# A change to a kernel

A Trainium2 kernel in raw Bass for eight cores. Each change is traced through the code before it is run; then its result is given, and at the end why.

## The inputs

From the reference program:

~~~python
D_MODEL = 1024
BATCH = 8
SEQ = 2048
DEPTH = 1
DEC_BATCH = 128
DEC_SEQ = 1
PAST_LEN = 16384
PAGE_SIZE = 128
N_META = 16
POOL_WINDOWS = (2, 4, 8, 16)
N_POOL_GROUPS = len(POOL_WINDOWS)
POOL_WIDTH = D_MODEL // 2
POOL_GC = POOL_WIDTH // N_POOL_GROUPS
POOL_OUT_GC = D_MODEL // N_POOL_GROUPS
POOL_BUF = max(POOL_WINDOWS) - 1
CONV_WIDTH = D_MODEL // 2
CONV_W = 3
D_FF = 2816
EPS = 1e-6
IN_SIZES = (POOL_WIDTH, CONV_WIDTH, CONV_WIDTH, CONV_WIDTH, D_MODEL, D_MODEL)
IN_SPLITS = tuple(int(s) for s in np.cumsum(IN_SIZES)[:-1])
IN_TOTAL = int(sum(IN_SIZES))
kernel_name = "pool_shortconv_gated_hybrid_step"
def setup_inputs(seed: int = 0) -> dict:
    key = jax.random.key(seed)
    ks = jax.random.split(key, 20)
    f32 = jnp.float32
    nrm = lambda k, shape, s: jax.random.normal(k, shape, f32) * s
    return {
        "x_prompt": nrm(ks[0], (BATCH, SEQ, D_MODEL), 1.0),
        "x_sample": nrm(ks[1], (DEC_BATCH, DEC_SEQ, D_MODEL), 1.0),
        "state_pool": nrm(ks[2], (DEPTH, DEC_BATCH, POOL_BUF, POOL_WIDTH), 1.0),
        "state_conv": nrm(ks[3], (DEPTH, DEC_BATCH, CONV_W - 1, CONV_WIDTH), 1.0),
        "state_ffn": nrm(ks[4], (DEPTH, DEC_BATCH, CONV_W - 1, 2 * D_FF), 1.0),
        "meta_tokens": nrm(ks[5], (N_META, D_MODEL), 1.0),
        "w_in": nrm(ks[6], (DEPTH, D_MODEL, IN_TOTAL), D_MODEL ** -0.5),
        "w_pool": nrm(ks[7], (DEPTH, N_POOL_GROUPS, POOL_GC, POOL_OUT_GC), POOL_GC ** -0.5),
        "pool_scale": 1.0 + nrm(ks[8], (DEPTH, D_MODEL), 0.05),
        "w_conv": nrm(ks[9], (DEPTH, CONV_W, CONV_WIDTH), CONV_W ** -0.5),
        "w_conv_out": nrm(ks[10], (DEPTH, CONV_WIDTH, D_MODEL), CONV_WIDTH ** -0.5),
        "w_o": nrm(ks[11], (DEPTH, D_MODEL, D_MODEL), D_MODEL ** -0.5),
        "w_up": nrm(ks[12], (DEPTH, D_MODEL, 2 * D_FF), D_MODEL ** -0.5),
        "w_ffn_conv": nrm(ks[13], (DEPTH, CONV_W, 2 * D_FF), CONV_W ** -0.5),
        "w_down": nrm(ks[14], (DEPTH, D_FF, D_MODEL), D_FF ** -0.5),
        "g_pre_mix": 1.0 + nrm(ks[15], (DEPTH, D_MODEL), 0.05),
        "g_post_mix": 1.0 + nrm(ks[16], (DEPTH, D_MODEL), 0.05),
        "g_pre_ffn": 1.0 + nrm(ks[17], (DEPTH, D_MODEL), 0.05),
        "g_post_ffn": 1.0 + nrm(ks[18], (DEPTH, D_MODEL), 0.05),
    }
~~~

## The kernel

This version passes the check below. Parts that the changes do not touch are left out, as marked.

~~~python
from contextlib import ExitStack
import numpy as np
import concourse.bass as bass
import concourse.mybir as mybir
from concourse.bass_utils import run_bass_kernel_spmd
F32 = mybir.dt.float32
BF16 = mybir.dt.bfloat16
AF = mybir.ActivationFunctionType
ALU = mybir.AluOpType
AX = mybir.AxisListType
NCORES = 8
NS = 16
D = 1024
# ... lines 14 to 20 left out
OA = (0, 512, 904, 1296, 1688)
NTA = 5
L = NTA - 1
# ... lines 24 to 27 left out
OB = (0, 448, 912, 1360, 1808)
NTB = 5
LB = NTB - 1
# ... lines 31 to 34 left out
NBL = TB_N[-1]
# ... lines 36 to 46 left out
F_OF = {x: i for i, x in enumerate(FSEQ)}
# ... lines 48 to 53 left out
VSUM = {4: ((1, 0), (1, 1), ALU.add), 3: ((0, 0), (0, 1), ALU.add), 2: ((0, 0), (1, 1), ALU.add),
# ... lines 55 to 74 left out
def downs(t, j):
    return [i for i, x in enumerate(WD.get(t, ())) if x == j]
# ... lines 77 to 79 left out
    def done(self, *key):
        n = len(self.now)
        assert key not in self.now, key
        self.now[key] = n
        return self.sems[n % len(self.sems)], self.step
    def at(self, *key):
        n = 0 if self.numbers is None else self.numbers[key]
        return self.sems[n % len(self.sems)], self.step * (n // len(self.sems) + 1)
# ... lines 88 to 98 left out
    def wait_ge(self, sem, n):
        if self.seen.get(id(sem), 0) < n:
            self.e.wait_ge(sem, n)
            self.seen[id(sem)] = n
def program(nc, numbers):
    stack = ExitStack()
    counts = {}
    def count(name, n=1, step=1):
        sems = [stack.enter_context(nc.semaphore(name + (str(i) if n > 1 else ""))) for i in range(n)]
        counts[name] = Count(sems, step, numbers and numbers[name])
        return counts[name]
    def din(name, shape):
        return nc.dram_tensor(name, list(shape), F32, kind="ExternalInput").ap()
    def dout(name, shape):
        return nc.dram_tensor(name, list(shape), F32, kind="ExternalOutput").ap()
# ... lines 114 to 134 left out
    xtok = nc.dram_tensor("xtok", [NBL, D], F32).ap()
# ... lines 136 to 172 left out
    def per_tile(n, bf16, offs):
        return [Buf(o, n, TA[t], bf16) for t, o in enumerate(offs)]
# ... lines 175 to 217 left out
    BW = KC * 64
# ... lines 219 to 225 left out
    WQ = {(4, 1): Buf(W0, 4, HW, True), (0, 0): Buf(W0 + 2 * DW, 4, HW, True),
          (4, 0): Buf(W0 + 16 * BW + 1024, 4, HW, True), (0, 1): Buf(W_DN[2].off, 4, HW, True)}
    bl = Alloc(ring.o)
    TB = [bl(2, NB)]
    Y = bl(KC, NB)
    bl = Alloc(GT[4].end)
    h2a = bl(KC, TB_N[0] + 8, True)
    assert Y.end <= h2a.off and h2a.end <= POOLB.off
    STG = Buf(bl.o, 1, 200)
    assert STG.end <= POOLB.off
    TB.append(bl(2, NB))
    g0 = bl(FC, TB_N[0], True)
    assert h2a.off >= GT[4].end and g0.end <= U.off, (h2a.off, g0.end)
    bl = Alloc(U.off + BW * NMID)
    g1 = bl(FC, NB, True)
    YSQ = bl(4, NB, True)
    TB.append(Buf(SD.off + NMX, 2, NB))
    SA = Buf(XSQ2[4].end - FH * NB // 4, FH, NB // 2, True)
    XTR = [(Buf(R[4].end, 8, 192), 0), (XB, 6)]
    assert XTR[0][0].end <= XSQ2[4].end and YSQ.end <= R[4].end and YSQ.off >= R[4].off + 4 * NA
    WST = [Buf(Y.off + HW // 2 * i, 1, HW, True) for i in range(5)], [Buf(R[4].end + 384 * i, 1, 768, True) for i in range(4)]
    assert WST[0][4].end <= Y.end and WST[1][3].end <= SA.end and Y.end <= GT[4].end
    SB5 = Buf(W_DN[3].off, FH, NB // 2, True)
    assert SB5.end <= W_DN[3].end
    bl = Alloc(XSQ2[4].end)
    h2b = bl(KC, NB + 8, True)
    PRE = Buf(h2b.off + 800, 44, NS)
    PREW = Buf(ST_CONV.off - 44 * NS, 44, NS)
    H2, G = [h2a, h2b], [g0, g1]
    ST_FFN = Buf(h2b.off, 44, 2 * NS)
    assert ST_FFN.end <= PREW.off and PRE.end <= h2b.end <= ST_CONV.off
    TAIL = Buf(h2b.off, 1, 44 * 18)
    assert XSQ2[0].end <= ST_CONV.off
    bl = Alloc(U.off)
    X3 = [Buf(W0 + 4 * DW, 4, TB_N[3]), bl(4, TB_N[3])]
    assert X3[0].end <= W0 + 16 * BW
    G4B = bl(1, D)
    XTOK = [bl(1, D), Buf(W0 + 16 * BW, 1, D)]
    YTOK = [bl(1, D), bl(1, D)]
    JUNK = bl(1, 512, True)
    assert bl.o <= U.off + BW * NMID
    HSB = Buf(ST_CONV.off - 180, 1, 180)
    HS = HSB.ap[:, 0, 0:176].rearrange("p (j h c) -> p j h c", h=2, c=2)
    assert h2b.end <= HSB.off
    def cc(col, n=1):
        return CST[:, col:col + n]
    mm_f, mm_g, mm_p, mm_c, mm_o = count("mm_f"), count("mm_g"), count("mm_p"), count("mm_c"), count("mm_o")
    mm_s, mm_u, mm_d, mm_l = count("mm_s"), count("mm_u"), count("mm_d"), count("mm_l")
    ac_sq, ac_rs, ac_v, ac_u, ac_raw = count("ac_sq"), count("ac_rs"), count("ac_v"), count("ac_u"), count("ac_raw")
    ac_cv, ac_halo, ac_sig, ac_o, ac_xq = count("ac_cv"), count("ac_halo"), count("ac_sig"), count("ac_o"), count("ac_xq")
    ac_hl, ac_hs, ac_t0, ac_silu = count("ac_hl"), count("ac_hs"), count("ac_t0"), count("ac_silu")
    ac_tail, ac_y, ac_yq, ac_end = count("ac_tail"), count("ac_y"), count("ac_yq"), count("ac_end")
    dv_eps, dv_raw, dv_h, dv_v, dv_c = count("dv_eps"), count("dv_raw"), count("dv_h"), count("dv_v"), count("dv_c")
    dv_u, dv_b, dv_cv, dv_pt, dv_pd = count("dv_u"), count("dv_b"), count("dv_cv"), count("dv_pt"), count("dv_pd")
    dv_m, dv_tree, dv_red, dv_er, dv_x = count("dv_m"), count("dv_tree"), count("dv_red"), count("dv_er"), count("dv_x")
# ... lines 281 to 287 stand in the diff
        b = banks[key]
        return ps[:, b * 512 + lo:b * 512 + n]
    def sb(n, lo=0):
        return ps[:, 7 * 512 + lo:7 * 512 + n]
    def gap(t, par, half):
        gb, h = G[t % 2], TB_N[t] // 2
        return gb.ap.rearrange("p (i two) n -> p i two n", two=2)[:, :, par, half * h:half * h + h]
    def tset(t, q):
        return TB[(FC * t + q) % 3]
    def ring_of(t, i):
        p, md = STEPS[i]
        return RING.index((t, p, md)) if (t, p, md) in RING else None
    def ring_mm(s):
        t, p, md = RING[s]
        return t, STEPS.index((p, md))
    ENDS = {}
    for _u, _groups in enumerate((((1, 0, 4), (0, 0, 4)), ((1, 0, 4), (0, 0, 2), (0, 2, 4)))):
        for _gi, (_h, _m0, _m1) in enumerate(_groups):
            _ks = [2 * i + (x ^ _h) for x in range(2) for i in range(FH)]
            _cuts = [0, FH, FC]
            if _u == 0 and _gi == 0:
                _ks = list(range(1, 15, 2)) + list(range(0, 16, 2)) + list(range(15, FC))
                _cuts = [0, 7, 15] + list(range(16, FC + 1))
            ENDS[_u, _gi] = (_h, _m0, _m1, _ks, _cuts)
    NG = (2, 3)
    def col(i):
        return RED.ap[:, :, :].rearrange("p a b -> p (a b)")[:, 4 * i:4 * i + 1]
    def four(x, c):
        return x.rearrange("p (h a i c) -> p h a i c", h=2, a=2, c=c)
    SMP = four(YTOK[1].ap[:, 0, 0:704], NS)
    HALVES = ((0, 6), (6, FH))
    ACCS = {"A": ((0, 0, ALU.add), (4, 1, ALU.add)), "B": ((0, 0, ALU.add),), "C": ((0, 0, ALU.add), (4, 0, ALU.add)),
            "D": ((0, 1, ALU.subtract), (4, 1, ALU.subtract)), "E": ((4, 1, ALU.subtract),)}
    PUTS = {"F": ((4, 0, 1.0), (4, 1, -1.0)), "G": ((0, 1, 1.0), (0, 0, -1.0))}
    def ypart(t, i, r2, half):
        md, h = STEPS[i][1], TB_N[t] // 2
        return Y.ap[:, r2 + 2 * md:r2 + 2 * md + 2, half * h:half * h + h]
    def dsrc(t, i):
        return bank(("d", t, i), TB_N[t]).rearrange("p (m c) -> p m c", m=2)
    CVS, CV_OLD = {}, {}
    for _t in range(NTA):
        for _c in range(4):
            CVS[_t, _c] = _c % CV[_t].n
            CV_OLD[_t, _c] = (_t, _c - CV[_t].n) if _c >= CV[_t].n else (_t - 1, 3) if _t > 1 else None
    def pair_before(t, j, n):
        i = FC * t + j - n
        return i // FC, i % FC
    XQ4 = {(0, 6): 0, (0, 9): 1, (0, 12): 2, (0, 13): 3}
    EXP_AT = {(0, 2): ("n1", L), (0, 19): ("n2", L), (2, 18): ("y", 1), (3, 15): ("y", 2)}
    WSC = [((0, HW),)] * 2 + [((0, 768), (768, HW - 768))] * 2
    WS_BUF, WS_OLD, WS_HAD = {}, {}, {}
    for _m in range(4):
        for _v in VSUM:
            for _c in range(len(WSC[_m])):
                _b = _m // 2, len(WS_BUF) % len(WST[_m // 2])
# ... lines 343 to 364 left out
    def tensor(e):
# ... lines 366 to 514 left out
        def down0(s):
# ... lines 516 to 518 left out
            q.wait_ge(*pl_g.at(0, FC - 1))
# ... lines 520 to 523 left out
        def down(t, i):
# ... lines 525 to 534 left out
            if p in "FG":
                q.wait_ge(*pl_g.at(t, FC - 2 if p == "F" else FC - 1))
                x = gap(t, 0, 0) if p == "F" else gap(t, 1, 1)
            else:
                q.wait_ge(*pl_sum.at(t, p, 8))
# ... lines 540 to 544 left out
        def end_group(u, gi):
            t = LB
            h, m0, m1, ks, cuts = ENDS[u, gi]
            take("l", u, gi)
            out = bank(("l", u, gi), 128 * (m1 - m0)).rearrange("p (m c) -> p m c", c=128)
            for a, z in zip(cuts, cuts[1:]):
# ... lines 551 to 554 left out
                q.wait_ge(*pl_g.at(t, max(ks[a:z])))
# ... lines 556 to 565 left out
        for i, (k, m) in enumerate(PARTS0):
# ... lines 567 to 636 left out
        for u in range(2):
            for gi in range(NG[u]):
                end_group(u, gi)
    def scalar(e):
        q = Queue(e)
        def copy(out, in_, scale=None):
            return e.activation(out=out, in_=in_, func=AF.Copy) if scale is None else e.activation(out=out, in_=in_, func=AF.Copy, scale=scale)
# ... lines 644 to 707 left out
        def v(t, c):
# ... lines 709 to 712 left out
            copy(P.ap[:, c, 4 + lo:4 + TA[t]], bank(("f", t, i), TA[t], lo)).then_inc(*ac_v.done(t, c))
        def u(t, c):
# ... lines 715 to 718 left out
            copy(U.ap[:, c, 16:16 + TA[t]], bank(("f", t, i), TA[t])).then_inc(*ac_u.done(t, c))
        def raw1(k):
            copy(RAW[1].ap[:, k, :], X[1].ap[:, k, :], cc(C_G1 + k)).then_inc(*ac_raw.done(k))
        def conv(t, c):
# ... lines 723 to 728 left out
            copy(CV[t].ap[:, s, lo:n], P.ap[:, c, 2 + lo:2 + n], cc(C_WC + c)).then_inc(*ac_cv.done(t, c))
        def halo_p(t, c):
            q.wait_ge(*dv_cv.at(t, c, 2))
            copy(P.ap[:, c, 2:4], P.ap[:, c, TA[t] + 2:TA[t] + 4]).then_inc(*ac_halo.done("p", t, c))
        def halo_u(t, c):
            q.wait_ge(*dv_pd.at(t, c))
            copy(U.ap[:, c, 1:16], U.ap[:, c, TA[t] + 1:TA[t] + 16]).then_inc(*ac_halo.done("u", t, c))
# ... lines 736 to 744 left out
        def wo(t, m):
# ... lines 746 to 757 left out
            copy(R[t].ap[:, m, lo:n], bank(("o", t, m), n, lo), cc(C_G2 + m)).then_inc(*ac_o.done("r", t, m))
# ... lines 759 to 767 left out
        def pieces(t, j):
# ... lines 769 to 771 left out
            return [(h, ps[:, b * 512:b * 512 + 512].unsqueeze(1), HS[:, JORD[j], h:h + 1, :]) for h, b in enumerate((b0, b1))]
        def halo_in(t, j):
            for h, bk, hs in pieces(t, j):
                q.wait_ge(*mm_u.at(t, j, h))
                q.wait_ge(*ac_hs.at(t - 1, j, 1))
                copy(bk[:, :, 0:2], hs).then_inc(*ac_hl.done(t, j, h))
        def halo_keep(t, j):
            n = TB_N[t]
            for h, bk, hs in pieces(t, j):
# ... lines 781 to 785 left out
                copy(hs, bk[:, :, n:n + 2]).then_inc(*ac_hs.done(t, j, h))
        def term0(t, j, h):
# ... lines 788 to 797 left out
            else:
                q.wait_ge(*pl_g.at(*pair_before(t, j, 3)))
            copy(tset(t, j).ap[:, h, 0:n], bank(("u", t, j, h), n), cc(C_WF + h * FC + JORD[j])).then_inc(*ac_t0.done(t, j, h))
        def tail(j, h):
# ... lines 802 to 804 left out
            copy(TAIL.ap[:, 0, 18 * fj:18 * fj + 18], bank(("u", t, j, h), n + NS + 2, n)).then_inc(*ac_tail.done(t, j, h))
# ... lines 806 to 810 left out
        def down0(s):
# ... lines 812 to 815 left out
            copy(Y.ap[:, m, 0:n], bank(("d", 0, s), n)).then_inc(*ac_y.done(0, s))
# ... lines 817 to 824 left out
        def puts(t, i):
# ... lines 826 to 828 left out
            for k, (r2, half, scale) in enumerate(PUTS[p]):
                copy(ypart(t, i, r2, half), dsrc(t, i), scale).then_inc(*ac_y.done(t, i, k))
# ... lines 831 to 841 left out
        def samples(k):
            o = SMP[:, 0, :, HALVES[k][0]:HALVES[k][1], :]
            q.wait_ge(*dv_smp.at(k, 2))
            e.activation(out=o, in_=o, func=AF.Silu).then_inc(*ac_end.done("s", k))
        def end_square(u, gi):
# ... lines 847 to 849 left out
            if (u, gi) != (0, 0):
                q.wait_ge(*ac_end.at("q", *((u, gi - 1) if gi else (0, 1))))
            e.activation(out=JUNK.ap[:, 0, 0:n], in_=bank(("l", u, gi), n), func=AF.Square, scale=D ** -0.5,
                         accum_out=col(8 * u + gi)).then_inc(*ac_end.done("q", u, gi))
        def end_log(u):
            q.wait_ge(*dv_end.at("b", u, NG[u] - 2))
            q.wait_ge(*ac_end.at("q", u, NG[u] - 1))
            e.activation(out=col(8 * u + 6), in_=col(8 * u + NG[u] - 1), func=AF.Ln, bias=col(8 * u + 3 + NG[u] - 2)).then_inc(*ac_end.done("l", u))
        def end_exp(u):
            q.wait_ge(*ac_end.at("l", u))
            e.activation(out=col(8 * u + 7), in_=col(8 * u + 6), func=AF.Exp, scale=-0.5).then_inc(*ac_end.done("e", u))
        for i, (k, m) in enumerate(PARTS0):
# ... lines 862 to 1020 left out
            for h in range(2):
                gate(t, m, h)
        for m in range(8):
            wo(t, m)
        def silu_tail(t, j):
            if t == LB:
                tail(j, 0)
            silu(t, j)
            if t == LB:
                tail(j, 1)
        LOG, EXP = {"n1": n1_log, "n2": n2_log, "y": y_log}, {"n1": n1_exp, "n2": n2_exp, "y": y_exp}
        for t in range(NTB):
            for j in range(FC):
                before = pair_before(t, j, 1)
                if t:
                    halo_in(t, j)
                if (t, j) == (LB, 15):
                    samples(0)
                term0(t, j, 0)
                if t < LB:
                    halo_keep(t, j)
                term0(t, j, 1)
                if before in EXP_AT:
                    EXP[EXP_AT[before][0]](EXP_AT[before][1])
                if (t, j) == (LB, 19):
                    ysq(LB - 1, 13)
                if (t, j) != (0, 0) and not downs(*before):
                    silu_tail(*before)
                if (t, j) == (2, 0):
                    y_log(0)
                    y_exp(0)
                if (t, j) in EXP_AT:
                    LOG[EXP_AT[t, j][0]](EXP_AT[t, j][1])
                if (t, j) in XQ4:
                    xq(L, XQ4[t, j])
                for i in downs(t, j):
                    if t == 1:
                        down0(i)
                    elif STEPS[i][0] in "FG":
                        puts(t - 1, i)
                if downs(t, j):
                    silu_tail(t, j)
                for i in downs(t, j):
                    if t > 1 and STEPS[i][0] in "DE" and (t, j) != (LB, 18):
                        ysq(t - 1, i)
        silu_tail(LB, FC - 1)
        samples(1)
        y_log(LB - 1)
        end_square(0, 0)
        y_exp(LB - 1)
        end_square(0, 1)
        end_log(0)
        end_square(1, 0)
        end_exp(0)
        end_square(1, 1)
        end_square(1, 2)
        end_log(1)
        end_exp(1)
    def vector(e):
        q = Queue(e)
        def tt(out, a, b, op):
            return e.tensor_tensor(out=out, in0=a, in1=b, op=op)
        def stt(out, a, s, b, op0=ALU.mult, op1=ALU.mult):
            return e.scalar_tensor_tensor(out=out, in0=a, scalar=s, in1=b, op0=op0, op1=op1)
        def x_g(t, k):
            if t:
                q.wait_ge(*d_pl.at("x", 1, k // 2))
            else:
                q.wait_ge(*d_sp.at("cst"))
                q.wait_ge(*d_sp.at("x0", [i for i, (a, n) in enumerate(PARTS0) if a <= k < a + n][0]))
            e.tensor_scalar(out=RAW[t].ap[:, k, :], in0=X[t].ap[:, k, :], scalar1=cc(C_G1 + k), scalar2=None,
                            op0=ALU.mult).then_inc(*dv_raw.done(t, k))
        def h(t, k):
            q.wait_ge(*ac_rs.at("pre", t, 1 if t != 1 else 2))
            stt(H[t].ap[:, k, :], X[t].ap[:, k, :], cc(C_G1 + k), SD.ap[:, PS[t][0], 0:TA[t]]).then_inc(*dv_h.done(t, k))
        def v(t, c):
            i, n, lo = F_OF["v", c], TA[t], lo_of(t, LOP)
            q.wait_ge(*mm_f.at(t, i))
            q.wait_ge(*ac_rs.at("pre", t, 2 if t == 0 else 1))
            if t:
                q.wait_ge(*ac_halo.at("p", t - 1, c))
            tt(P.ap[:, c, 4 + lo:4 + n], bank(("f", t, i), n, lo), SD.ap[:, PS[t][1], lo:n], ALU.mult).then_inc(*dv_v.done(t, c))
        def u(t, c):
            i, n = F_OF["u", c], TA[t]
            q.wait_ge(*mm_f.at(t, i))
            q.wait_ge(*ac_rs.at("pre", t, 1 if t == 0 else 2))
            if t:
                q.wait_ge(*ac_halo.at("u", t - 1, c))
            tt(U.ap[:, c, 16:16 + n], bank(("f", t, i), n), SD.ap[:, PS[t][0], 0:n], ALU.mult).then_inc(*dv_u.done(t, c))
        def c_(t, c):
            i, n, lo = F_OF["c", c], TA[t], lo_of(t, LOP)
            q.wait_ge(*mm_f.at(t, i))
            q.wait_ge(*(dv_v if raw(t, F_OF["v", c]) else ac_v).at(t, c))
            p = P.ap[:, c, 4 + lo:4 + n]
            tt(p, bank(("f", t, i), n, lo), p, ALU.mult).then_inc(*dv_c.done(t, c))
        def tap(t, c, k):
            n, lo = TA[t], lo_of(t, LO)
            cv = CV[t].ap[:, CVS[t, c], lo:n]
            q.wait_ge(*(ac_cv.at(t, c) if k == 1 else dv_cv.at(t, c, 1)))
            stt(cv, P.ap[:, c, 2 + k + lo:2 + k + n], cc(C_WC + 4 * k + c), cv, op1=ALU.add).then_inc(*dv_cv.done(t, c, k))
        def tap_s(c, k):
            t = L
            cs = CV[t].ap[:, CVS[t, c], SCA:NA]
            sc = ST_CONV.ap[:, c, :].rearrange("p (r s) -> p r s", r=2)
            q.wait_ge(*dv_cv.at(t, c, 2 + k))
            q.wait_ge(*d_sp.at("st_conv"))
            if k == 0:
                ins = e.tensor_scalar(out=cs, in0=sc[:, 0, :], scalar1=cc(C_WC + c), scalar2=None, op0=ALU.mult)
            elif k == 1:
                ins = stt(cs, sc[:, 1, :], cc(C_WC + 4 + c), cs, op1=ALU.add)
            else:
                ins = stt(cs, P.ap[:, c, 4 + SCA:4 + NA], cc(C_WC + 8 + c), cs, op1=ALU.add)
            ins.then_inc(*dv_cv.done(t, c, 3 + k))
        def b(t, c):
            i, n, lo = F_OF["b", c], TA[t], lo_of(t, LO)
            q.wait_ge(*mm_f.at(t, i))
# ... lines 1137 to 1139 left out
            tt(BGCV[t].ap[:, c, lo:n], bank(("f", t, i), n, lo), CV[t].ap[:, CVS[t, c], lo:n], ALU.mult).then_inc(*dv_b.done(t, c))
        def pool_add(t, c, i):
# ... lines 1142 to 1151 left out
            tt(PT[t].ap[:, i % 2, at:n], src[:, at:n], src[:, at - s:n - s], ALU.add).then_inc(*dv_pt.done(t, c, i))
# ... lines 1153 to 1161 left out
        def pool_first(k):
            t, c, lo = 0, 3, LO
            if k == 0:
                tt(RED.ap[:, c, lo:16], PT[t].ap[:, c % 2, 16 + lo:32], CST[:, C_IC + 16 * c + lo:C_IC + 16 * c + 16],
                   ALU.mult).then_inc(*dv_pt.done(t, c, "f"))
# ... lines 1167 to 1170 left out
        def state_sum(c):
# ... lines 1172 to 1175 left out
            ins = (e.tensor_copy(out=RED.ap[:, c, :], in_=st[:, 14, :]) if w == 2 else
                   e.tensor_reduce(out=RED.ap[:, c, :], in_=st[:, 16 - w:15, :].rearrange("p r s -> p s r"), axis=AX.X, op=ALU.add))
            ins.then_inc(*dv_red.done(c))
        def pool_s(c, k):
            t, tm = L, RED.ap[:, c, :]
            un = U.ap[:, c, 16 + SCA:16 + NA]
            if k == 0:
                q.wait_ge(*dv_red.at(c))
                q.wait_ge(*ac_u.at(t, c))
                tt(tm, tm, un, ALU.add).then_inc(*dv_pt.done(t, c, "t"))
# ... lines 1186 to 1199 left out
        def Bm(t, m):
# ... lines 1201 to 1204 left out
            tt(g, bank(("c", t, m), n, lo), g, ALU.mult).then_inc(*dv_m.done("b", t, m))
        def M(t, m):
# ... lines 1207 to 1210 left out
            tt(MERGED[t].ap[:, m, lo:n], GT[t].ap[:, 2 * m % 4, lo:n], GT[t].ap[:, (2 * m + 1) % 4, lo:n],
               ALU.add).then_inc(*dv_m.done("m", t, m))
        def tree(name, t, w):
# ... lines 1214 to 1222 left out
            tt(x.ap[:, 0:w, 0:n], x.ap[:, 0:w, 0:n], x.ap[:, w:2 * w, 0:n], ALU.add).then_inc(*dv_tree.done(name, t, w if w > 1 else "end"))
        def pair_add(i):
# ... lines 1225 to 1228 left out
            tt(x.ap[:, 0:2, 0:n], x.ap[:, 0:2, 0:n], x.ap[:, 2 * i:2 * i + 2, 0:n], ALU.add).then_inc(*dv_tree.done("pre", 1, i))
        def er(t, i):
# ... lines 1231 to 1234 left out
            tt(r, r, SD.ap[:, 1, lo:n].unsqueeze(1).to_broadcast([128, 2, n - lo]), ALU.mult).then_inc(*dv_er.done(t, i))
# ... lines 1236 to 1244 left out
        def tap2(t, j, h_, k):
# ... lines 1246 to 1251 left out
            stt(x_, ps[:, b0 + k:b0 + k + n], cc(C_WF + 44 * k + h_ * FC + JORD[j]), x_, op1=ALU.add).then_inc(*dv_tap.done(t, j, h_, k))
# ... lines 1253 to 1269 left out
        def x_tok(pos):
            (buf, first), k = XTR[pos >= 6], (pos + 4) % 8
            c0 = T0B + OB[LB] - OA[L]
# ... lines 1273 to 1276 left out
            e.transpose(out=buf.flat.rearrange("p (c g i) -> p c g i", c=8, i=32)[:, :, pos - first, :],
                        in_=R[L].ap[:, k, c0:c0 + NBL].rearrange("p (c i) -> p c i", i=32)).then_inc(*dv_xt.done(pos))
        def ysq_add(t, i):
            n = TB_N[t]
            q.wait_ge(*ac_yq.at(t, i))
            tt(YSQ.ap[:, 0:2, 0:n], YSQ.ap[:, 0:2, 0:n], YSQ.ap[:, 2:4, 0:n], ALU.add).then_inc(*dv_yq.done(t, i))
        def ysq_end(t):
            n, i = TB_N[t], 13 if t else 7
            q.wait_ge(*dv_yq.at(t, i))
            tt(YSQ.ap[:, 0, 0:n], YSQ.ap[:, 0, 0:n], YSQ.ap[:, 1, 0:n], ALU.add).then_inc(*dv_yq.done(t, "end"))
        def acc(t, i):
# ... lines 1288 to 1292 left out
            for k, (r2, half, op) in enumerate(ACCS[p]):
# ... lines 1294 to 1299 left out
        def y_x(i):
# ... lines 1301 to 1304 left out
            tt(y2, y2, X3[i // 2].ap[:, 2 * (i % 2):2 * (i % 2) + 2, 0:n], ALU.add).then_inc(*dv_end.done("y", i))
        def samples(k):
# ... lines 1307 to 1309 left out
            for h_ in range(2):
                q.wait_ge(*ac_tail.at(LB, 2 * hi - 1, 1))
                q.wait_ge(*mm_u.at(LB, 13, 1))
                tt(SMP[:, h_, :, lo:hi, :], tl[:, h_, :, lo:hi, 2:18], w2[:, h_, :, lo:hi].unsqueeze(3).to_broadcast([128, 2, hi - lo, NS]),
                   ALU.mult).then_inc(*dv_smp.done(k, h_))
            for h_ in range(2):
# ... lines 1316 to 1318 left out
                tt(o, o, pr[:, h_, :, lo:hi, :], ALU.add).then_inc(*dv_smp.done(k, 2 + h_))
        def samples_end(k):
# ... lines 1321 to 1323 left out
            q.wait_ge(*ac_end.at("s", k))
            tt(G[LB % 2].ap.rearrange("p (i a) n -> p a i n", a=2)[:, :, lo:hi, n - NS:n], SMP[:, 0, :, lo:hi, :], SMP[:, 1, :, lo:hi, :],
               ALU.mult).then_inc(*dv_smp.done(k, 4))
        def end_gain(u_, gi):
            h_, m0, m1, _, _ = ENDS[u_, gi]
            n, c0, g = 128 * (m1 - m0), 512 * h_ + 128 * m0, (4 * h_ + m0 + 4) % 8
            mbi = lambda x_: x_.rearrange("p (m b i) -> p m b i", b=4, i=32)
            q.wait_ge(*ac_end.at("q", u_, gi))
# ... lines 1332 to 1334 left out
            tt(YTOK[u_].ap[:, 0, :].rearrange("p (b g i) -> p g b i", b=4, i=32)[:, g:g + m1 - m0], mbi(bank(("l", u_, gi), n)),
               mbi(G4B.ap[:, 0, c0:c0 + n]), ALU.mult).then_inc(*dv_end.done("g", u_, gi))
        def end_sum(u_, gi):
            q.wait_ge(*ac_end.at("q", u_, gi))
            if gi:
                q.wait_ge(*dv_end.at("b", u_, gi - 1))
            e.tensor_scalar(out=col(8 * u_ + 3 + gi), in0=col(8 * u_ + gi), scalar1=col(8 * u_ + 2 + gi) if gi else EPS, scalar2=None,
                            op0=ALU.add).then_inc(*dv_end.done("b", u_, gi))
        def end_out(u_, c0, n):
            yk = YTOK[u_].ap[:, 0, c0:c0 + n]
            q.wait_ge(*ac_end.at("e", u_))
            q.wait_ge(*dv_end.at("g", u_, NG[u_] - 1))
            q.wait_ge(*d_sp.at("xtok", u_))
            stt(yk, yk, col(8 * u_ + 7), XTOK[u_].ap[:, 0, c0:c0 + n], op1=ALU.add).then_inc(*dv_end.done("o", u_, c0))
# ... lines 1349 to 1641 left out
            elif j == 20:
                x(L, 0)
                x(L, 1)
        x(L, 2)
        x(L, 3)
        tap2(1, 0, 0, 1)
        for k in range(4, 8):
            x(L, k)
        tap2(1, 0, 0, 2)
        tap2(1, 0, 1, 1)
        tap2(1, 0, 1, 2)
        for j in range(1, FC):
            pair(1, j)
            for m, v_, c in WS_AT.get(j, ()):
                wsum(m, v_, c)
            for pos in XT_AT.get(j, ()):
                x_tok(pos)
            for i in downs(1, j):
                if i in (3, 5, 7):
                    ysq_add(0, i)
                if i == 7:
                    ysq_end(0)
        for t in range(2, NTB):
            for j in range(FC):
                pair(t, j)
                for m in Y_OUT.get((t, j), ()):
                    y(t - 2 + (j > 9), m)
                for i in downs(t, j):
                    if STEPS[i][0] not in "FG":
                        acc(t - 1, i)
                for i in downs(t, j) if (t, j) != (LB, 18) else ():
                    if i > 10:
                        ysq_add(t - 1, i)
                    if i == 13:
                        ysq_end(t - 1)
                if (t, j) == (LB, 19):
                    ysq_add(t - 1, 13)
                    ysq_end(t - 1)
                if (t, j) == (LB, 14):
                    samples(0)
                    samples_end(0)
        samples(1)
        samples_end(1)
        end_gain(0, 0)
        for m in (0, 1, 4, 5, 2, 3, 6, 7):
            y(LB - 1, m)
        y_x(1)
        y_x(3)
        end_sum(0, 0)
        end_gain(0, 1)
        end_gain(1, 0)
        end_sum(1, 0)
        end_out(0, 0, 512)
        end_out(0, 512, 512)
        end_gain(1, 1)
# ... lines 1697 to 1704 stand in the diff
            q.wait_ge(*d_pl.turn())
            e.dma_start(out=out, in_=in_, max_dma_last_dim=mx).then_inc(*d_pl.done(*key))
        def load(buf, src, m, *key):
            per = src.shape[2]
            send(buf.flat[:, m * per:(m + 1) * per], src[m], *key, mx=2048)
        def w_up_in(k):
            if k < 16:
                q.wait_ge(*mm_f.at(L, k))
            elif k >= 28:
                q.wait_ge(*mm_g.at(L, (k - 28) // 2, k % 2))
            else:
                q.wait_ge(*dv_b.at(L, 3))
                q.wait_ge(*dv_pd.at(L, 3))
                q.wait_ge(*pl_small.at(3))
            if 9 <= k < 25:
                q.wait_ge(*mm_c.at(L, (k - 9) // 2))
            elif 25 <= k < 33:
                q.wait_ge(*mm_o.at(L, max(2, k - 25)))
            elif k >= 33:
                q.wait_ge(*mm_u.at(0, k - 33, 1))
            send(W_UP.ap(k), w_up[k], "w_up", k, mx=2048)
        def w_dn_in(s):
            if s < NW:
                q.wait_ge(*mm_u.at(0, 12 + 2 * s, 1))
            else:
                q.wait_ge(*mm_d.at(0, s - NW))
                q.wait_ge(*d_sp.at("w_dnb", s - NW))
                for v in VSUM:
                    q.wait_ge(*dv_ws.at(v, (s - NW) // 2, 0))
            send(W_DN[s % NW].flat, w_dn[ROWS[s]], "w_dn", s, mx=2048)
        def x2(t, i):
            n, lo, k = TA[t], lo_of(t, LO), 2 * i
            xs = (xT[t][i].rearrange("p (c n) -> p c n", c=2) if t else xT[t][k:k + 2].rearrange("c p n -> p c n"))[:, :, lo:n]
            q.wait_ge(*dv_er.at(t, i))
            q.wait_ge(*d_pl.turn())
            e.dma_start(out=R[t].ap[:, k:k + 2, lo:n], in_=xs, accum_op=ALU.add, max_dma_last_dim=4096).then_inc(*d_pl.done("x2", t, i))
        def er(i, what):
            r = R[L].ap[:, 2 * i:2 * i + 2, :]
            if what == "r":
                q.wait_ge(*ac_rs.at("n1", L, 1))
                ins = e.tensor_tensor(out=r, in0=r, in1=SD.ap[:, 0, 0:NA].unsqueeze(1).to_broadcast([128, 2, NA]), op=ALU.mult)
            else:
                q.wait_ge(*pl_er.at(i, "r"))
                ins = e.tensor_tensor(out=r, in0=r, in1=X[L].ap[:, 2 * i:2 * i + 2, :], op=ALU.add)
            ins.then_inc(*pl_er.done(i, what))
        def product(t, j):
            n = TB_N[t] - (NS if t == LB else 0)
            T = tset(t, j)
            q.wait_ge(*ac_silu.at(t, j))
            q.wait_ge(*dv_tap.at(t, j, 1, 2))
            if t == 0:
                if j > 14:
                    for h in range(2):
                        q.wait_ge(*d_sp.at("h2", 3, h))
            elif t == 1:
# ... lines 1760 to 1767 left out
            e.tensor_tensor(out=G[t % 2].ap[:, j, 0:n], in0=T.ap[:, 0, 0:n], in1=T.ap[:, 1, 0:n], op=ALU.mult).then_inc(*pl_g.done(t, j))
        def operand(t, p, i):
            h, k = TB_N[t] // 2, min(FH, i + 4)
            (p0, h0), (p1, h1), op, out = {
                "A": ((0, 0), (1, 1), ALU.add, SA), "B": ((1, 0), (1, 1), ALU.add, SB5), "C": ((1, 0), (0, 0), ALU.subtract, None),
                "D": ((1, 1), (0, 1), ALU.subtract, SA), "E": ((0, 0), (0, 1), ALU.add, None)}[p]
            q.wait_ge(*pl_g.at(t, 2 * k - 1))
# ... lines 1775 to 1793 left out
            elif p == "C":
                q.wait_ge(*pl_sum.at(t, "B", i))
            elif p == "D":
                q.wait_ge(*mm_d.at(t, 5))
            else:
                q.wait_ge(*pl_sum.at(t, "D", i))
            o = gap(t, p0, h0) if p == "C" else gap(t, p1, h1) if p == "E" else out.ap[:, :, 0:h]
            e.tensor_tensor(out=o[:, i:k, :], in0=gap(t, p0, h0)[:, i:k, :], in1=gap(t, p1, h1)[:, i:k, :], op=op).then_inc(*pl_sum.done(t, p, i))
        def y_out(t, i):
# ... lines 1803 to 1807 left out
            e.dma_start(out=yT[:, 2 * i:2 * i + 2, lo:lo + n], in_=Y.ap[:, 2 * i:2 * i + 2, 0:n], accum_op=ALU.add,
                        max_dma_last_dim=4096).then_inc(*d_pl.done("yo", t, i))
        def y_x(i):
# ... lines 1811 to 1814 left out
            e.tensor_tensor(out=y2, in0=y2, in1=X3[i // 2].ap[:, 2 * (i % 2):2 * (i % 2) + 2, 0:n], op=ALU.add).then_inc(*pl_yr.done(i))
# ... lines 1816 to 1821 left out
        for i in range(4):
            send(X[1].flat[:, 2 * i * NA:2 * (i + 1) * NA], xT[1][i], "x", 1, i)
        for i in range(8, 20):
            load(W_IN, w_in, i, "w_in", i)
        load(W_POOL, w_pool, 0, "w_pool")
        for m in range(2, 8):
            load(W_IN, w_in, 16 + 2 * m, "w_in", 16 + 2 * m)
            load(W_CO, w_co, m - 2, "w_co", m - 2)
            load(W_IN, w_in, 17 + 2 * m, "w_in", 17 + 2 * m)
        load(W_CO, w_co, 6, "w_co", 6)
        for m in range(8):
            if m < 7:
                q.wait_ge(*dv_h.at(1, min(KC - 1, (BW * (m + 1) - 1) // NA)))
            load(W_O, w_o, m, "w_o", m)
            if m == 0:
                load(W_CO, w_co, 7, "w_co", 7)
        for t in range(L - 1):
            for i in range(4):
                x2(t, i)
            if t == 1:
                st = ST_FFN.flat.rearrange("p (c r s) -> p c r s", c=44, r=2)
                q.wait_ge(*d_sp.at("st_ffn"))
                for r in range(2):
                    e.tensor_tensor(out=st[:, :, r, :], in0=st[:, :, r, :], in1=cc(C_WF + 44 * r, 44).unsqueeze(2).to_broadcast([128, 44, NS]),
                                    op=ALU.mult).then_inc(*pl_ffn.done(r))
                q.wait_ge(*pl_ffn.at(1))
                e.tensor_tensor(out=PREW.ap, in0=st[:, :, 0, :], in1=st[:, :, 1, :], op=ALU.add).then_inc(*pl_ffn.done("sum"))
        for k in range(9):
            w_up_in(k)
        for i in range(4):
            x2(L - 1, i)
        sg = STG.ap[:, 0, :]
        q.wait_ge(*ac_u.at(L, 3))
        q.wait_ge(*dv_c.at(L, 3))
        q.wait_ge(*mm_g.at(3, 7, 1))
        for i, (lo, n, src) in enumerate(((0, 15, U.ap[:, :, 16 + SCA - 15:16 + SCA]), (60, 2, P.ap[:, :, 4 + SCA - 2:4 + SCA]),
                                          (68, NS, U.ap[:, :, 16 + SCA:16 + NA]), (132, NS, P.ap[:, :, 4 + SCA:4 + NA]))):
            e.tensor_copy(out=sg[:, lo:lo + 4 * n].rearrange("p (c n) -> p c n", c=4), in_=src).then_inc(*pl_small.done(i))
        for k in range(9, 34):
            w_up_in(k)
        for t in range(NTB):
            for j in range(FC):
                if t == 0 and j < 10:
                    w_up_in(j + 34)
                if t == 0 and 12 <= j < 19 and j % 2 == 0:
                    w_dn_in((j - 12) // 2)
                product(t, j)
                for i, what in ER_AT.get((t, j), ()):
                    er(i, what)
                if t == 1 and j in (9, 10, 12, 13):
                    w_dn_in(NW + (9, 10, 12, 13).index(j))
                for s in SUMS.get((t, j), ()):
                    operand(*s)
                for s in YO_AT.get((t, j), ()):
# ... lines 1876 to 1881 stand in the diff
            q.wait_ge(*d_sp.turn())
            e.dma_start(out=out, in_=in_).then_inc(*d_sp.done(*key))
        def x_in(t, i):
            n = TA[t]
            if t == 2:
                q.wait_ge(*dv_h.at(0, KC - 1))
                q.wait_ge(*dv_pd.at(0, 3))
                q.wait_ge(*d_pl.at("w_o", 7))
            else:
                q.wait_ge(*dv_h.at(t - 1, KC - 1))
            send(X[t].flat[:, 4 * i * n:4 * (i + 1) * n].rearrange("p (c n) -> p c n", c=2), xT[t][2 * i:2 * i + 2].rearrange("c p n -> p c n"),
                 "x", t, i)
        def x2_out(t, h):
            lo, n = lo_of(t, LO), min(TA[t], NTOK - NBL - OA[t])
            for i in (2 * h, 2 * h + 1):
                q.wait_ge(*(pl_er.at(i, "x") if t == L else d_pl.at("x2", t, i)))
            send(yT[:, 4 * h:4 * h + 4, OA[t] + lo:OA[t] + n], R[t].ap[:, 4 * h:4 * h + 4, lo:n], "y", t, h)
        def h2_out(t):
            n, lo = TA[t], lo_of(t, LO)
            for h in range(2):
                q.wait_ge(*dv_x.at(t, 4 * h + 3))
                send(h2T[:, 4 * h:4 * h + 4, OA[t] + lo:OA[t] + n], H2S[t].ap[:, 4 * h:4 * h + 4, lo:n], "h2", t, h)
        def h2_in(t):
            lo, n = T0B + OB[t] - 2, TB_N[t] + 2
            for a in tiles_a(lo, lo + n):
                for h in range(2):
                    q.wait_ge(*d_sp.at("h2", a, h))
            if t == 0:
                q.wait_ge(*mm_g.at(3, 7, 1))
            elif t == 1:
                q.wait_ge(*d_sp.at("pre"))
            else:
                q.wait_ge(*mm_u.at(t - 2, FC - 1, 1))
            send(H2[t % 2].ap[:, :, 0:n], h2T[:, :, lo:lo + n], "h2in", t)
        def w_dn_out(s):
            q.wait_ge(*d_pl.at("w_dn", s))
            if s >= NW:
                q.wait_ge(*mm_d.at(0, s))
            send(w_dnb[ROWS[s]], W_DN[s % NW].flat, "w_dnb", s)
        def w_sum_out(m, v, c=0):
            lo, n = WSC[m][c]
            q.wait_ge(*dv_ws.at(v, m, c))
            send(w_dns[v, m, :, lo:lo + n], WS_BUF[m, v, c].flat[:, 0:n], "wds", v, m, c)
        def x_tok_out(i):
            buf, first = XTR[i]
            w = buf.width // 32
            q.wait_ge(*dv_xt.at(first + w - 1))
            for b in range(4):
                send(xtok[:, b * 256 + 32 * first:b * 256 + 32 * (first + w)].rearrange("(c j) x -> j c x", j=32), buf.ap[32 * b:32 * b + 32],
                     "xt", i, b)
        def quarters(r0, o, md):
            r = r0 + 2 * md
            return w_dnb[r:r + 2, :, o * HW:o * HW + HW].rearrange("m p c -> p m c")
        def ring(s):
# ... lines 1936 to 1961 left out
        for i, (k, m) in enumerate(PARTS0):
# ... lines 1963 to 2029 left out
        send(o_pool_sa, st_pool_d[:, :, NS:15 * NS], "o3")
        send(o_conv_st, st_conv_d, "o5")
        for s in range(12, 17):
            ring(s)
        h2_in(4)
        for s in range(17, 29):
            ring(s)
        q.wait_ge(*mm_u.at(3, 10, 1))
        send(o_ffn_st, st_ffn_d, "o7")
        for s in range(29, 31):
            ring(s)
        q.wait_ge(*mm_u.at(3, FC - 1, 1))
        q.wait_ge(*d_sp.at("pre"))
        send(PRE.flat, pre_d, "pre_in")
        for s in range(31, 36):
            ring(s)
        q.wait_ge(*mm_d.at(LB - 1, 4))
        quarter_in(4, 1, 0)
        q.wait_ge(*mm_u.at(LB, 7, 1))
        quarter_in(4, 1, 1)
        ring(36)
        q.wait_ge(*mm_u.at(LB, 9, 1))
        quarter_in(0, 0, 0)
        ring(37)
        quarter_in(0, 0, 1)
        q.wait_ge(*mm_u.at(LB, 12, 1))
        quarter_in(0, 1, 1)
        q.wait_ge(*mm_u.at(LB, 13, 1))
        quarter_in(0, 1, 0)
        lo = T0B + OB[LB - 1]
        for i in range(2):
            q.wait_ge(*mm_u.at(LB, 14 + i, 1))
            for a in tiles_a(lo, lo + TB_N[LB - 1]):
                q.wait_ge(*d_sp.at("y", a, i))
            send(X3[i].ap, yT[:, 4 * i:4 * i + 4, lo:lo + TB_N[LB - 1]], "x3", i)
        q.wait_ge(*mm_u.at(LB, 16, 1))
        send(G4B.ap[:, 0, :], g4_d, "g4")
        q.wait_ge(*mm_u.at(LB, 17, 1))
        quarter_in(4, 0, 0)
        q.wait_ge(*mm_u.at(LB, 18, 1))
        quarter_in(4, 0, 1)
        for u in range(2):
            q.wait_ge(*mm_u.at(LB, 19 + u, 1))
            for i in range(2):
                for b in range(4):
                    q.wait_ge(*d_sp.at("xt", i, b))
            send(XTOK[u].ap[:, 0, :], xtok[128 * u:128 * u + 128, :], "xtok", u)
        q.wait_ge(*ac_tail.at(LB, FC - 1, 1))
        send(o_ffn_tail, TAIL.ap[:, 0, :], "o8")
        lo, n = T0B + OB[LB - 1], TB_N[LB - 1]
        for i in (0, 2, 1, 3):
            q.wait_ge(*(dv_end.at("y", i) if i % 2 else pl_yr.at(i)))
            send(yT[:, 2 * i:2 * i + 2, lo:lo + n], Y.ap[:, 2 * i:2 * i + 2, 0:n], "yo", LB - 1, i)
        for k in range(len(d_pl.sems)):
            q.wait_ge(*d_pl.final(k))
# ... lines 2085 to 2093 stand in the diff
            q.wait_ge(*d_sp.nth(k))
    with nc.Block() as block:
        block.tensor(tensor)
        block.scalar(scalar)
        block.vector(vector)
        block.gpsimd(gpsimd)
        block.sync(sync)
    stack.close()
    return {name: c.now for name, c in counts.items()}
def build_nc():
    numbers = program(bass.Bass("TRN2", target_bir_lowering=False), None)
    nc = bass.Bass("TRN2", target_bir_lowering=False)
    program(nc, numbers)
    return nc
def _blk(w, nk):
    K, C = w.shape
    return np.ascontiguousarray(w.reshape(nk, 128, C // 128, 128).transpose(1, 2, 0, 3))
def _vec(v):
    return v.reshape(-1, 128).T
_NC_CACHE = {}
def kernel(x_prompt, x_sample, state_pool, state_conv, state_ffn, meta_tokens, w_in, w_pool,
           pool_scale, w_conv, w_conv_out, w_o, w_up, w_ffn_conv, w_down, g_pre_mix,
           g_post_mix, g_pre_ffn, g_post_ffn):
    f = np.float32
    x_prompt = np.asarray(x_prompt, f); x_sample = np.asarray(x_sample, f)
    state_pool = np.asarray(state_pool, f); state_conv = np.asarray(state_conv, f)
    state_ffn = np.asarray(state_ffn, f); meta_tokens = np.asarray(meta_tokens, f)
    B = x_prompt.shape[0]
    win = np.asarray(w_in, f)[0]
    win_b = _blk(win, KC)[:, WIN_ORDER]
    wpool = np.asarray(w_pool, f)[0]
    wpool_b = wpool.transpose(1, 0, 2).reshape(128, 4, 2, 128)
    wco_b = _blk(np.asarray(w_conv_out, f)[0], 4)
    wo_b = _blk(np.asarray(w_o, f)[0], KC)
    wup_b = _blk(np.asarray(w_up, f)[0], KC)
    order = []
    for j in JORD:
        order += [j, FC + j]
    wup_b = wup_b[:, order]
    wdn_b = _blk(np.asarray(w_down, f)[0], FC)
    cst = np.zeros((128, 256), f)
    cst[:, C_G1:C_G1 + 8] = _vec(np.asarray(g_pre_mix, f)[0])
    cst[:, C_G2:C_G2 + 8] = _vec(np.asarray(g_post_mix, f)[0])
    cst[:, C_G3:C_G3 + 8] = _vec(np.asarray(g_pre_ffn, f)[0])
    cst[:, C_G4:C_G4 + 8] = _vec(np.asarray(g_post_ffn, f)[0])
    cst[:, C_PS:C_PS + 8] = _vec(np.asarray(pool_scale, f)[0])
    wc = np.asarray(w_conv, f)[0]
    cst[:, C_WC:C_WC + 12] = wc.reshape(3, 4, 128).transpose(2, 0, 1).reshape(128, 12)
    wf = np.asarray(w_ffn_conv, f)[0]
    cst[:, C_WF:C_WF + 132] = wf.reshape(3, 44, 128).transpose(2, 0, 1).reshape(128, 132)
    for c, w in enumerate(WINS):
        for t in range(16):
            cst[:, C_IC + 16 * c + t] = 1.0 / min(w, t + 1)
    shared = {
        "w_in": np.ascontiguousarray(win_b.reshape(128, 32, -1).transpose(1, 0, 2)),
# ... lines 2149 to 2205 left out
~~~

## The check

Each version is built for the chip and then run in the instruction-level simulator with its race detector on. The run must end, and the outputs must be finite and agree with the reference within bounds. A version can fail by a data race, a semaphore race, a deadlock, NaN or inf, wrong values, a read of memory that it has not written, or a refusal by the build. The simulator fills memory that was never written with NaN and refuses most reads of bytes that still belong to an earlier tile. The race detector takes semaphore waits and drains, with what follows from them, as order. Queue order serves between TensorE's matmuls and transposes, except in the row-tile case below; on another engine it does not order a compute instruction's write after an earlier compute instruction's read, whatever the distance. It also counts as data races, when nothing orders them, two engines on one PSUM bank and 32-partition quadrant, reads included; two matmuls from different row tiles of one tiling mode into one bank and quadrant; and two Pool instructions in which different Q7 cores both read or both write the same 16 partitions, the cores being counted from each operand's start partition. A wait on an engine's compute instruction covers its earlier compute instructions. Most reads of SBUF or PSUM bytes last written under another tensor's name are refused, padding included.

## Change 1, to the kernel above

~~~diff
--- before.py
+++ after.py
@@ -281,7 +281,7 @@
     dv_tap, dv_ws, dv_xt, dv_yq = count("dv_tap"), count("dv_ws"), count("dv_xt"), count("dv_yq")
     dv_acc, dv_y, dv_smp, dv_end = count("dv_acc"), count("dv_y"), count("dv_smp"), count("dv_end")
     pl_init, pl_ffn, pl_small, pl_er = count("pl_init"), count("pl_ffn"), count("pl_small"), count("pl_er")
-    pl_g, pl_sum, pl_yr = count("pl_g"), count("pl_sum"), count("pl_yr")
+    pl_g, pl_sum, pl_yr, pl_end = count("pl_g"), count("pl_sum"), count("pl_yr"), count("pl_end")
     d_sp, d_pl = count("d_sp", 14, 16), count("d_pl", 16, 16)
     banks = {}
     def bank(key, n, lo=0):
@@ -1697,8 +1697,7 @@
         end_sum(1, 1)
         end_gain(1, 2)
         end_out(1, 0, 512)
-        end_out(1, 512, 320)
-        end_out(1, 832, 192)
+        end_out(1, 512, 256)
     def gpsimd(e):
         q = Queue(e)
         def send(out, in_, *key, mx=4096):
@@ -1876,6 +1875,13 @@
                     y_out(*s)
         for i in (0, 2):
             y_x(i)
+        u, c0, n = 1, 768, 256
+        yk = YTOK[u].ap[:, 0, c0:c0 + n]
+        q.wait_ge(*d_sp.at("xtok", u))
+        q.wait_ge(*dv_end.at("g", u, NG[u] - 1))
+        q.wait_ge(*ac_end.at("e", u))
+        e.scalar_tensor_tensor(out=yk, in0=yk, scalar=col(8 * u + 7), in1=XTOK[u].ap[:, 0, c0:c0 + n], op0=ALU.mult,
+                               op1=ALU.add).then_inc(*pl_end.done())
     def sync(e):
         q = Queue(e)
         def send(out, in_, *key):
@@ -2085,9 +2091,9 @@
         n = len(d_sp.now)
         for k in range(n - 9, n - 4):
             q.wait_ge(*d_sp.nth(k))
-        for u, cuts in enumerate((((0, 512), (512, 512)), ((0, 512), (512, 320), (832, 192)))):
+        for u, cuts in enumerate((((0, 512), (512, 512)), ((0, 512), (512, 256), (768, 256)))):
             for c0, n in cuts:
-                q.wait_ge(*dv_end.at("o", u, c0))
+                q.wait_ge(*(pl_end.at() if (u, c0) == (1, 768) else dv_end.at("o", u, c0)))
                 send(y_end[128 * u:128 * u + 128, c0:c0 + n], YTOK[u].ap[:, 0, c0:c0 + n], "yl", u, c0)
         n = len(d_sp.now)
         for k in range(n - 9, n):
~~~

### Trace

1. The diff, hunk by hunk.
   - Semaphores: one new counter `pl_end`, a single semaphore with step 1.
   - Vector tail: `end_out(1, 512, 320)` and `end_out(1, 832, 192)` become `end_out(1, 512, 256)`, which touches YTOK[1] columns 512..767. The key ("o", 1, 832) disappears from `dv_end`.
   - GpSimd tail: after `y_x(0)` and `y_x(2)`, three waits (xtok 1, gain group (1, 2), exponential of u = 1). One `scalar_tensor_tensor` follows over YTOK[1] columns 768..1023, with col(15) as scalar and XTOK[1] columns 768..1023 as the second tensor. It increments `pl_end`.
   - Sync tail: the cuts of u = 1 become 0..511, 512..767 and 768..1023, and the third one waits on `pl_end`.

2. Do the columns still cover the row? For u = 1 they are 512 + 256 + 256 = 1024. Vector writes 0..511 and 512..767 and GpSimd writes 768..1023. The three stores use the same starts and lengths. Coverage is whole, with no overlap.

3. Does the counter work with an empty key? `done(self, *key)` gives key `()`, and n = 0 on the first use. It returns the semaphore with step 1, so `.then_inc(sem, 1)`. `at()` looks up `self.numbers[()]`, which is 0, and returns a wait for value 1 (1 * (0 // 1 + 1)). In the first build pass `numbers is None` gives n = 0 too. `done` is called once, so the assertion `key not in self.now` holds. One increment meets one wait.

4. `dv_end` loses a net one increment. Every target on it is computed by `at` from the numbers of the first pass. The only printed consumer of ("o", 1, 832) was the sync cut loop, which no longer asks for it: `pl_end.at() if (u, c0) == (1, 768) else dv_end.at("o", u, c0)`. With the new cuts the keys asked are ("o",0,0), ("o",0,512), ("o",1,0) and ("o",1,512). All four are made by `end_out`.

5. Sync's counting by position: `range(n - 9, n - 4)` is taken before the loop and `range(n - 9, n)` after it. The loop still makes five sends (2 + 3), so both windows name the same DMAs as before. The ring of 14 DMA semaphores sees the same number of sends.

6. Is the GpSimd read of YTOK[1][768..1023] ordered after its writer? The writers are `end_gain(1, gi)`, each putting groups `g:g + m1 - m0` of the "p (b g i)" view into `YTOK[u_]`. With i = 32 and eight g, each b block is 256 columns, so columns 768..1023 are b = 3 with every g. All three gain groups are therefore needed.
   - ENDS for u = 1: (h 1, m 0..3) gives g = 0..3; (0, 0..1) gives g = 4, 5; (0, 2..3) gives g = 6, 7.
   - The wait is `dv_end.at("g", u, NG[u] - 1)`, which is ("g", 1, 2). The vector tail runs gain(1,0), gain(1,1), sum(1,1), gain(1,2), and this last one has the greatest ordinal of the three. A wait on an engine's compute instruction covers its earlier compute instructions, so all eight g are in.

7. The other operands. col(15) is column 60 of the RED view, which holds 4 × 16 = 64 columns going by `RED.ap[:, c, :]` over four c. Its writer is `end_exp(1)` with `out=col(8 * u + 7)`, done key ("e", 1), and GpSimd waits on exactly that. XTOK[1] is written by the sync DMA keyed ("xtok", 1), also waited. `at` on `d_sp` names that DMA's slot among the 14 semaphores with a multiple of 16. The Trainium skill says only the full 16 means that all of a DMA's data has landed. It also warns about two DMAs in flight on one semaphore; `q.wait_ge(*d_sp.turn())` precedes each send. Its body is in a left-out line, but it is unchanged and the number of sends is too.

8. Who else touches the GpSimd output bytes? SMP covers YTOK[1] columns 0..703, so the ScalarE silu and the sample sums stay below 768. Vector's `end_out(1, 512, 256)` stops at 767. Earlier tenants of that SBUF (W_UP blocks from U.off) are read by matmuls. The gain writes to the same bytes come after these, and GpSimd comes after the gains. The output equals in0 exactly, in place, in one instruction.

9. GpSimd neighbours. Before it are `y_x(0)` and `y_x(2)`, which write slices of Y and read X3, disjoint from YTOK[1], XTOK[1] and RED. The Trainium skill warns that consecutive Pool instructions do not order the Q7 cores against each other. That matters if the new instruction used bytes of the preceding one, or if different Q7 cores both read or both write the same 16 partitions. It does not, and all are 128-partition operands from partition 0, so the cores match their partitions. After it GpSimd has nothing printed.

10. Can it deadlock? GpSimd now waits on Vector (gain(1,2)), ScalarE (exp 1) and the xtok DMA. Gain(1,2) needs `ac_end` "q" of (1,2), and that needs the last matmul group. Matmul groups need products, which GpSimd issued before this point. Sync sends xtok 1 after waits on mm_u(LB, 20) and the "xt" DMAs. It reaches the "yo" stores, which wait on `pl_yr` from `y_x(0)` and `y_x(2)`, both ahead of the new instruction on GpSimd. No printed wait of Vector, ScalarE or TensorE names `pl_end`. Only sync's last cut does, so no cycle forms.

11. Python scoping. `u, c0, n = 1, 768, 256` makes `u` local to `gpsimd`. Printed nested functions there that use n assign their own, and `n` was already a local through `for i, (lo, n, src)`. No printed use of `u` precedes it.

12. Is the instruction legal on GpSimd? Operands are SBUF fp32 only, so the rule against PSUM is kept. The scalar is a [128, 1] fp32 pointer, and all start at partition 0, which satisfies the compiler's start-partition comparison that the Trainium skill states for `scalar_tensor_tensor`. Every other printed GpSimd compute is `tensor_tensor` or `tensor_copy`; whether the build takes `scalar_tensor_tensor` on this engine the Trainium skill does not say. This remains the open point.

13. Arithmetic: YTOK * col(15) + XTOK in fp32, the same operators in the same order as `stt(..., op1=ALU.add)` with its default mult. Values stay the same up to rounding.

14. Weighing. The riskiest new access is GpSimd's read of YTOK[1][768..1023], closed by `q.wait_ge(*dv_end.at("g", u, NG[u] - 1))`. The store is closed by `pl_end.at()`. No race, deadlock or wrong count follows from the printed lines. The remaining risk is a refusal of the instruction on GpSimd, for which no line speaks. The forecast is a pass.

Verdict before the run: it passes the check (chance of passing: 66 in 100).

### Result

The version was refused by the build.

~~~text
ValueError: I-7516: Engine Pool is invalid for TensorScalarPtr instruction. Must be DVE. A scalar_tensor_tensor runs only on the Vector engine (DVE), and the compiler refuses the program. Use nc.vector.scalar_tensor_tensor
  line 2180, in kernel: _NC_CACHE["nc"] = build_nc()
  line 2110, in build_nc: numbers = program(bass.Bass("TRN2", target_bir_lowering=False), None)
  line 2105, in program: block.gpsimd(gpsimd)
  line 1883, in gpsimd: e.scalar_tensor_tensor(out=yk, in0=yk, scalar=col(8 * u + 7), in1=XTOK[u].ap[:, 0, c0:c0 + n], op0=ALU.mult,
~~~

## Trying a fix

I-7516 says that a `scalar_tensor_tensor` (TensorScalarPtr) must run on the Vector engine and that Pool is invalid for it. Line 1883 is the new GpSimd instruction on `yk`; 2105 and 2110 only lead to it. Step 12 left this point open. The repair has to keep columns 768..1023 on GpSimd, so it must build YTOK times col(15) plus XTOK from allowed instructions. Printed GpSimd code already uses `tensor_tensor`, also with a `to_broadcast` operand. A multiply by the broadcast column and an in-place add supply it. The add reads what the multiply wrote, so a wait on `pl_end` goes between them, and the last increment keeps the empty key that sync asks for. Every other printed GpSimd compute is `tensor_tensor` or `tensor_copy`; none needs mending.

~~~diff
--- before.py
+++ after.py
@@ -1877,10 +1877,11 @@
             y_x(i)
         u, c0, n = 1, 768, 256
-        yk = YTOK[u].ap[:, 0, c0:c0 + n]
+        yk = YTOK[u].ap[:, 0:1, c0:c0 + n]
         q.wait_ge(*d_sp.at("xtok", u))
         q.wait_ge(*dv_end.at("g", u, NG[u] - 1))
         q.wait_ge(*ac_end.at("e", u))
-        e.scalar_tensor_tensor(out=yk, in0=yk, scalar=col(8 * u + 7), in1=XTOK[u].ap[:, 0, c0:c0 + n], op0=ALU.mult,
-                               op1=ALU.add).then_inc(*pl_end.done())
+        e.tensor_tensor(out=yk, in0=yk, in1=col(8 * u + 7).unsqueeze(2).to_broadcast([128, 1, n]), op=ALU.mult).then_inc(*pl_end.done("m"))
+        q.wait_ge(*pl_end.at("m"))
+        e.tensor_tensor(out=yk, in0=yk, in1=XTOK[u].ap[:, 0:1, c0:c0 + n], op=ALU.add).then_inc(*pl_end.done())
     def sync(e):
         q = Queue(e)
~~~

Both replacements are `tensor_tensor` on SBUF, a form that the accepted kernel already runs on GpSimd. The multiply raises `pl_end` to 1 and GpSimd waits for it; the add raises it to 2, which `pl_end.at()` now names, so sync's store follows both. The new risks are the shape of the broadcast [128, 1] column and a fault in the tail that the refusal hid. The waits traced in steps 6 to 10 still stand, so a pass is likely. Chance of passing: 88 in 100.

The patched version passed the check.

The pass confirms that the build takes both `tensor_tensor` forms, the `[128, 1, n]` broadcast included, and that the waits satisfy the check; the patched version was not run on a chip. The patch cures the fault and keeps the columns on GpSimd. It gives up the fused form for two instructions with a wait between them, since the add reads what the multiply wrote; no run tried it without that wait. The multiply could likely also stand on Vector, which no run tested.

## Why change 1 failed

The deciding rule comes from the build's message: the instruction behind `scalar_tensor_tensor` belongs to the Vector engine alone, whatever its operands, waits and values. Before the change the same arithmetic stood in `end_out` as `stt(yk, yk, col(8 * u_ + 7), ...)`, and `stt` there is a Vector call, so the choice of engine protected it.

On a chip. The build refuses this version, so no program exists and nothing reaches a chip.

The trace in hindsight. Step 14 went wrong: it forecast a pass. Step 12 had opened the right question, whether the build takes `scalar_tensor_tensor` on GpSimd, and left it open. What it did check was memory space, fp32 and start partitions, and these do not settle which engine may run the instruction.

The printed code held a warning. Step 12 noted that every other printed GpSimd compute is `tensor_tensor` or `tensor_copy`. It did not add that every other printed `scalar_tensor_tensor` goes through Vector's `stt`. That is a hint, not a proof: the engine rule had to be known, and the open point deserved more weight than a pass at 66 gives.

The recounts of steps 2, 3, 5 and 6 hold for the version as changed. In the patched version `pl_end` has two increments, and `pl_end.at()` names the second. Step 14 named a refusal as the remaining risk without making it the forecast. The pass of the patched version, which keeps the three waits before the GpSimd work, showed no second fault behind the refusal.

To carry over. When a change moves an instruction to another engine, check first that the builder allows that instruction on that engine, apart from operands and waits. A `scalar_tensor_tensor` is refused on GpSimd, and a kernel that uses it only on Vector gives no evidence that it may move.
